# A change to a kernel

A Trainium2 kernel in Tile. Each change is traced through the code before it is run; then its result is given, and at the end why.

## The inputs

From the reference program:

~~~python
D_MODEL = 1024
BATCH = 1
SEQ = 1024
DEPTH = 1
DEC_BATCH = 1
DEC_SEQ = 64
PAST_LEN = 256
CHUNK = 64
GLA_HEADS = 4
GLA_DK = 32
GLA_DV = 64
GLA_RANK = 16
GLA_TAU = 16.0
S5_GROUPS = 16
S5_CH = 16
S5_STATE = 64
S5_DT_MIN = 0.001
S5_DT_MAX = 0.1
FOX_HEADS = 8
FOX_HD = 64
FOX_BIAS_INIT = 4.0
Q_BLOCK = 128
MEM_TOKENS = 256
MEM_HEADS = 4
MEM_HD = 256
D_FF = 2816
CONV_W = 3
LN_EPS = 1e-5
DN_ALPHA = (2 * DEPTH) ** 0.25
DN_BETA = (8 * DEPTH) ** -0.25
GLA_W = GLA_HEADS * GLA_DV
S5_W = S5_GROUPS * S5_CH
FOX_W = FOX_HEADS * FOX_HD
MIX_W = GLA_W + S5_W + FOX_W
IN_SPLITS = (GLA_HEADS * GLA_DK, GLA_HEADS * GLA_DK, GLA_W, GLA_W, GLA_RANK, S5_W, FOX_W, FOX_W, FOX_W, FOX_HEADS)
IN_COL_SCALE = (1.0, 1.0, DN_BETA, 1.0, 1.0, 1.0, 1.0, 1.0, DN_BETA, 1.0)
N_IN = sum(IN_SPLITS)
kernel_name = 'hybrid_gla_s5_fox_streaming_encoder_step'
_first_inputs = setup_inputs
_narrow_inputs = setup_inputs
~~~

The reference program's inputs, by name, type and shape:

~~~text
x_prompt: float32 [1, 1024, 1024]
x_sample: float32 [1, 64, 1024]
mem_prompt: float32 [1, 256, 1024]
state_gla: float32 [1, 1, 4, 32, 64]
state_s5_re: float32 [1, 1, 16, 64]
state_s5_im: float32 [1, 1, 16, 64]
cache_fox_k: float32 [1, 1, 256, 8, 64]
cache_fox_v: float32 [1, 1, 256, 8, 64]
cache_fox_logf: float32 [1, 1, 256, 8]
cache_mem_k: float32 [1, 1, 256, 4, 256]
cache_mem_v: float32 [1, 1, 256, 4, 256]
state_ffn_conv: float32 [1, 1, 2, 5632]
ln_in_g: float32 [1024]
ln_in_b: float32 [1024]
w_in: float32 [1, 1024, 2584]
gla_w_a2: float32 [1, 16, 128]
gla_b_a: float32 [1, 128]
gla_norm_g: float32 [1, 64]
s5_lam_re: float32 [1, 16, 64]
s5_lam_im: float32 [1, 16, 64]
s5_log_dt: float32 [1, 16, 64]
s5_b_re: float32 [1, 16, 64, 16]
s5_b_im: float32 [1, 16, 64, 16]
s5_c_re: float32 [1, 16, 16, 64]
s5_c_im: float32 [1, 16, 16, 64]
s5_d: float32 [1, 256]
s5_w_glu: float32 [1, 256, 256]
s5_b_glu: float32 [1, 256]
fox_b_f: float32 [1, 8]
w_mix_out: float32 [1, 1024, 1024]
ln1_g: float32 [1, 1024]
ln1_b: float32 [1, 1024]
mem_w_q: float32 [1, 1024, 1024]
mem_w_k: float32 [1, 1024, 1024]
mem_w_v: float32 [1, 1024, 1024]
mem_w_o: float32 [1, 1024, 1024]
ln2_g: float32 [1, 1024]
ln2_b: float32 [1, 1024]
ffn_w_up: float32 [1, 1024, 5632]
ffn_conv_w: float32 [1, 3, 5632]
ffn_conv_b: float32 [1, 5632]
ffn_w_down: float32 [1, 2816, 1024]
ln3_g: float32 [1, 1024]
ln3_b: float32 [1, 1024]
~~~

## The kernel

This version passes the check below. Parts that the changes do not touch are left out, as marked.

~~~python
import math
from contextlib import ExitStack
import concourse.bass as bass
import concourse.tile as tile
from concourse import mybir
from concourse._compat import with_exitstack
from concourse.masks import make_identity
F32 = mybir.dt.float32
F32R = mybir.dt.float32r
BF16 = mybir.dt.bfloat16
I32 = mybir.dt.int32
U8 = mybir.dt.uint8
# ... lines 13 to 15 left out
ADD, SUB, MUL, MIN, MAX = ALU.add, ALU.subtract, ALU.mult, ALU.min, ALU.max
T = 1088
TP = 1024
NT = 9
KD = 8
DFF = 2816
NF = DFF // 128
EXT = 1092
# ... lines 24 to 32 left out
class Arena:
    def __init__(self, ap):
        self.ap = ap
        self.pos = 0
        self.size = ap.shape[1]
# ... lines 38 to 51 left out
def hybrid_layer(ctx: ExitStack, tc: tile.TileContext, I, O):
    nc = tc.nc
    V, S, G, PE, SY = nc.vector, nc.scalar, nc.gpsimd, nc.tensor, nc.sync
    mem = ctx.enter_context(tc.tile_pool(name="mem", bufs=1))
    psum = ctx.enter_context(tc.tile_pool(name="psum", bufs=1, space=bass.MemoryType.PSUM))
    dram = ctx.enter_context(tc.tile_pool(name="dram", bufs=1, space=bass.MemoryType.DRAM))
    def region(tag, cols, dtype, name):
        return mem.tile([128, cols], dtype, tag=tag, name=name)
    def psd(name="psd"):
        return psum.tile([128, 2, 512], F32, tag="D", name=name, bufs=2)
    def pst(name="pst"):
        return psum.tile([128, 512], F32, tag="T", name=name, bufs=2)
    turn = [0]
    def pse(name="pse", tag=None):
        turn[0] ^= 1
        return psum.tile([128, 512], F32, tag=tag or "EF"[turn[0]], name=name)
    def slot(shape, dtype, name):
        return mem.tile(shape, dtype, tag="sp", name=name, bufs=4)
    def small(shape, name, dtype=F32, bufs=2):
        return mem.tile(shape, dtype, tag=name, name=name, bufs=bufs)
    ident = mem.tile([128, 128], F32, tag="ident", name="ident")
    make_identity(nc, ident)
    identb = mem.tile([128, 128], BF16, tag="identb", name="identb")
    V.tensor_copy(out=identb, in_=ident)
    maskb = mem.tile([128, 128], BF16, tag="maskb", name="maskb")
    G.memset(maskb, 0.0)
    G.affine_select(out=maskb, in_=maskb, pattern=[[-1, 128]], compare_op=ALU.is_ge, fill=NEG, base=0,
                    channel_multiplier=1)
    gmask = mem.tile([128, 128], U8, tag="gmask", name="gmask")
    gmf = mem.tile([128, 128], F32, tag="misc", name="gmf")
    G.memset(gmf, 1.0)
    G.affine_select(out=gmf, in_=gmf, pattern=[[1, 128]], compare_op=ALU.is_ge, fill=0.0, base=0, channel_multiplier=-1)
    G.memset(gmf[0:64, 64:128], 0.0)
    V.tensor_copy(out=gmask, in_=gmf)
    mhalf = mem.tile([128, 8], F32, tag="mhalf", name="mhalf")
    G.memset(mhalf, -0.5)
    def split_weights(src, n, name, eng=None):
        raw = mem.tile([128, 1024], F32, tag="raw", name=name + "_raw", bufs=2)
        hi = mem.tile([128, 1024], F32R, tag="whi", name=name + "_hi", bufs=4)
        lo = mem.tile([128, 1024], F32R, tag="wlo", name=name + "_lo", bufs=4)
        SY.dma_start(out=raw[:, :n], in_=src)
        S.activation(out=hi[:, :n], in_=raw[:, :n], func=AF.Copy)
        (eng or G).tensor_tensor(out=lo[:, :n], in0=raw[:, :n], in1=hi[:, :n].bitcast(F32), op=SUB)
        return hi, lo
    def rstd_of(v, n, name):
        y = small([128, n], name + "_y")[0:v.shape[0]]
        G.tensor_scalar(out=y, in0=v, scalar1=EPS, scalar2=None, op0=ADD)
        G.tensor_tensor(out=y, in0=y, in1=mhalf[0:v.shape[0], 0:n], op=ALU.pow)
        return y
    def load_ln(g, b):
        t = mem.tile([128, 2, 1024], F32, tag="lnw", name="lnw")
        SY.dma_start(out=t[:, 0, :], in_=g.partition_broadcast(128))
        SY.dma_start(out=t[:, 1, :], in_=b.partition_broadcast(128))
        return t[:, 0, :], t[:, 1, :]
    def mean_var(x, acc):
        mv = small([128, 2], "ln_mv")
        if acc:
            V.tensor_scalar(out=mv[:, 0:1], in0=acc[0], scalar1=-1.0 / 32768, scalar2=None, op0=MUL)
            S.activation(out=acc[1], in_=x, func=AF.Square, scale=1.0 / 32, bias=mv[:, 0:1], accum_out=mv[:, 1:2])
        else:
            st = small([128, 2, 6], "ln_st")
            for c in range(2):
                V.bn_stats(out=st[:, c, :], in_=x[:, 512 * c:512 * c + 512])
            V.bn_aggr(out=mv, in_=st)
        return mv
    def layer_norm(x, lnw, mul=None, acc=None):
        mv = mean_var(x, acc)
        y = rstd_of(mv[:, 1:2], 1, "ln")
        nb = small([128, 1], "ln_nb")
        G.tensor_scalar(out=nb, in0=mv[:, 0:1], scalar1=y, scalar2=32.0 if acc else -1.0, op0=MUL, op1=MUL)
        S.activation(out=x, in_=x, func=AF.Identity, scale=y, bias=nb)
        c = mul or 0
        if c:
            G.tensor_tensor(out=x[:, 0:c], in0=x[:, 0:c], in1=lnw[0][:, 0:c], op=MUL)
        V.tensor_tensor(out=x[:, c:], in0=x[:, c:], in1=lnw[0][:, c:], op=MUL)
        G.tensor_tensor(out=x, in0=x, in1=lnw[1], op=ADD)
    def last_norm(x, lnw, store, sums=None, st=None):
        m = x.shape[0]
        mv = small([128, 2], "ln_mv")[0:m]
# ... lines 131 to 151 left out
    def to_features(x, hi, lo, pos, m, wide=False):
# ... lines 153 to 160 left out
    PASSES = ((0, 0), (0, 1), (1, 0))
# ... lines 162 to 172 left out
        ps = psd("ps_a")
# ... lines 174 to 182 left out
    R1, R2, R3, R4, R5 = "R1", "R2", "R3", "R4", "R5"
    def token_rows(name):
        a, b = region(R4, 5120, F32, name + "a"), region(R5, 4608, F32, name + "b")
        return [a[:, 1024 * i:1024 * i + 1024] for i in range(5)] + [b[:, 1024 * i:1024 * i + 1024] for i in range(4)], b[:, 4096:4608]
# ... lines 187 to 214 left out
        st = slot([128, 512], F32, "fv_st")
        S.activation(out=st[0:m], in_=ps[0:m], func=AF.Copy)
        S.dma_start(out=out_rows(fvo, i), in_=st[0:m])
# ... lines 218 to 223 left out
        SY.dma_start(out=memx[i], in_=I["mem_prompt"][0, 128 * i:128 * i + 128, :])
# ... lines 225 to 247 left out
    def load_x(i, after=None):
# ... lines 249 to 251 left out
        SY.dma_start(out=xr[i][0:m], in_=I["x_prompt"][0, t0:t0 + m, :] if i < 8 else I["x_sample"][0])
# ... lines 253 to 270 left out
        S.dma_start(out=hd[128 * i:128 * i + 128, :], in_=xr[i])
# ... lines 272 to 274 left out
        S.activation(out=xst[:, :, z, :], in_=xs[z][:, :, TP:T].bitcast(F32), func=AF.Copy)
# ... lines 276 to 289 left out
    def a_tiles(src, xs, todo):
        ws = [split_weights(src[i], 1024, "wa") for i, _ in todo]
# ... lines 292 to 297 left out
        st = slot([128, 8, 68], F32, "su_st")
# ... lines 299 to 318 left out
    def q_evac(p, last=False):
        def st(name):
            if last:
                return mem.tile([128, 2, 272], F32R, tag="raw", name=name, bufs=2)
# ... lines 323 to 333 left out
    SY.dma_start(out=foxb, in_=I["fox_b_f"][0].partition_broadcast(128))
    s5_0 = ln1.pos
    def b1_evac(ps, i, t0, m):
        S.activation(out=gv[0:m, i, :], in_=ps[0:m, 0:256], func=AF.Copy)
        V.tensor_tensor(out=FG[0:m, i, 0:8], in0=ps[0:m, 256:264], in1=foxb[0:m], op=ADD)
        V.tensor_copy(out=FG[0:m, i, 32:48], in_=ps[0:m, 264:280])
    def b2_evac(ps, i, t0, m):
        S.activation(out=go[0:m, i, :], in_=ps[0:m, 0:256], func=AF.Copy)
    fko = [O["fox_k_p"].rearrange("a b t h d -> (a b t) (h d)"), O["fox_k_s"].rearrange("a b t h d -> (a b t) (h d)")]
    def fk_evac(ps, i, t0, m):
        st = slot([128, 512], F32, "fk_st")
        if m < 128:
            V.memset(st, 0.0)
        S.activation(out=st[0:m], in_=ps[0:m], func=AF.Copy)
        S.dma_start(out=out_rows(fko, i), in_=st[0:m])
# ... lines 349 to 352 left out
        S.activation(out=hl[:, 0, :, 0:m], in_=pt[:, :, 0:m], func=AF.Copy)
        V.tensor_tensor(out=hl[:, 1, :, 0:m], in0=pt[:, :, 0:m], in1=hl[:, 0, :, 0:m].bitcast(F32), op=SUB)
# ... lines 355 to 359 left out
        SY.dma_start(out=U[16 * (7 - j):16 * (8 - j)], in_=suD.rearrange("(g c) j n -> c j g n", c=16)[:, j])
# ... lines 361 to 363 left out
    SY.dma_start(out=spar, in_=I["s5_par"].rearrange("p (a g) -> p a g", a=4))
    bxy = a3(4, 16, 16)
    SY.dma_start(out=bxy, in_=I["s5_bc"].rearrange("p (a g c) -> p a g c", a=4, g=16))
# ... lines 367 to 379 left out
    SY.dma_start(out=dcol, in_=I["s5_dT"])
    bglu = ln1(2)
    SY.dma_start(out=bglu, in_=I["s5_bg"])
    V.tensor_scalar(out=bglu, in0=bglu, scalar1=0.5, scalar2=None, op0=MUL)
    V.tensor_tensor(out=DI, in0=bc(ident[0:16, 0:16], 1, 16), in1=bc(dcol, 2, 16), op=MUL)
# ... lines 385 to 387 left out
        V.tensor_scalar(out=k, in0=x, scalar1=-87.0, scalar2=88.0, op0=MAX, op1=MIN)
        V.tensor_scalar(out=w, in0=k, scalar1=1.4426950408889634, scalar2=MAGIC, op0=MUL, op1=ADD)
        V.tensor_scalar(out=w, in0=w, scalar1=MAGIC, scalar2=None, op0=SUB)
        V.scalar_tensor_tensor(out=r, in0=w, scalar=-0.693359375, in1=k, op0=MUL, op1=ADD)
        V.scalar_tensor_tensor(out=r, in0=w, scalar=2.12194440e-4, in1=r, op0=MUL, op1=ADD)
        V.tensor_scalar(out=p, in0=r, scalar1=1.9875691500e-4, scalar2=None, op0=MUL)
        for c in (1.3981999507e-3, 8.3334519073e-3, 4.1665795894e-2, 1.6666665459e-1, 5.0000001201e-1, 1.0):
            V.scalar_tensor_tensor(out=p, in0=p, scalar=c, in1=r, op0=ADD, op1=MUL)
        V.tensor_scalar(out=w.bitcast(I32), in0=w, scalar1=127.0, scalar2=8388608.0, op0=ADD, op1=MUL)
        V.scalar_tensor_tensor(out=out, in0=p, scalar=1.0, in1=w, op0=ADD, op1=MUL)
    def sincos(sn, cs, x, n):
        k, r, z, a, b, j, f, d = (tmp(n) for _ in range(8))
        V.tensor_scalar(out=k, in0=x, scalar1=2.0 / math.pi, scalar2=MAGIC, op0=MUL, op1=ADD)
        V.tensor_scalar(out=k, in0=k, scalar1=MAGIC, scalar2=None, op0=SUB)
        V.scalar_tensor_tensor(out=r, in0=k, scalar=-1.5703125, in1=x, op0=MUL, op1=ADD)
        V.scalar_tensor_tensor(out=r, in0=k, scalar=-4.837512969970703125e-4, in1=r, op0=MUL, op1=ADD)
        V.scalar_tensor_tensor(out=r, in0=k, scalar=-7.549789948768648e-8, in1=r, op0=MUL, op1=ADD)
        V.tensor_tensor(out=z, in0=r, in1=r, op=MUL)
        V.tensor_scalar(out=a, in0=z, scalar1=-1.9515295891e-4, scalar2=None, op0=MUL)
        for c in (8.3321608736e-3, -1.6666654611e-1):
            V.scalar_tensor_tensor(out=a, in0=a, scalar=c, in1=z, op0=ADD, op1=MUL)
        V.scalar_tensor_tensor(out=a, in0=a, scalar=1.0, in1=r, op0=ADD, op1=MUL)
        V.tensor_scalar(out=b, in0=z, scalar1=2.443315711809948e-5, scalar2=None, op0=MUL)
        for c in (-1.388731625493765e-3, 4.166664568298827e-2, -0.5):
            V.scalar_tensor_tensor(out=b, in0=b, scalar=c, in1=z, op0=ADD, op1=MUL)
        V.tensor_scalar(out=b, in0=b, scalar1=1.0, scalar2=None, op0=ADD)
        V.tensor_scalar(out=f, in0=k, scalar1=0.25, scalar2=-0.375, op0=MUL, op1=ADD)
        V.tensor_scalar(out=f, in0=f, scalar1=MAGIC, scalar2=None, op0=ADD)
        V.tensor_scalar(out=f, in0=f, scalar1=MAGIC, scalar2=None, op0=SUB)
# ... lines 417 to 435 left out
    SN, CS = ln1(9, 16), ln1(9, 16)
# ... lines 437 to 487 left out
    for qd in range(4):
# ... lines 489 to 500 left out
        for lv in range(1, 8):
            m = 1 << (lv - 1)
            wc, ws = (bc(t[:, lv, gs], 2, m) for t in (CS, SN))
# ... lines 504 to 585 left out
    for mt in range(2):
        for l0, nl in ((0, 3), (3, 3), (6, 2)):
# ... lines 588 to 591 left out
            S.activation(out=sg[:, l0:l0 + nl, :].rearrange("p l n -> p (l n)"), in_=ps, func=AF.Tanh,
                         bias=bglu[:, mt:mt + 1], scale=0.5)
# ... lines 594 to 609 left out
    u1, LA, u2, u3 = a3(T), a3(T), a3(T), a3(T)
# ... lines 611 to 697 left out
    def gla_front(i):
        t0, m = token_tile(i)
        ts = slice(t0, t0 + m)
# ... lines 701 to 703 left out
        for h in range(4):
            hs = slice(32 * h, 32 * h + 32)
# ... lines 706 to 708 left out
        PE.matmul(sc[0:m, 0:4 * m], lhsT=gk[:, ts], rhs=qb[:, :, 0:m], start=True, stop=True)
        V.copy_predicated(out=scm[0:m, :, 0:m], mask=bc(gmask[0:m, 0:m], 1, 4),
                          data=sc[0:m, 0:4 * m].rearrange("p (h l) -> p h l", h=4))
        po = pse("gl_o")
# ... lines 713 to 721 left out
    def gla_back(i0):
        n = min(2, NT - i0)
# ... lines 724 to 726 left out
        S.activation(out=sq, in_=gg, func=AF.Tanh, scale=0.5)
# ... lines 728 to 730 left out
        S.activation(out=sq, in_=og, func=AF.Square, scale=0.125)
        ss = small([128, 8], "gl_ss")[:, 0:4 * n]
        V.tensor_reduce(out=ss, in_=sq.rearrange("p i (h e) -> p (i h) e", h=4), axis=AX.X, op=ADD)
        rs = rstd_of(ss, 4 * n, "gl")
# ... lines 735 to 737 left out
        pt = pse("gl_t").rearrange("p (a t) -> p a t", a=2)
        for i in range(n):
            for a in range(2):
                PE.transpose(pt[:, a, 128 * i:128 * i + 128], og[:, i, 128 * a:128 * a + 128], ident)
        S.activation(out=OT[:, :, 0:W], in_=pt[:, :, 0:W], func=AF.Copy)
        S.dma_start(out=mixD.rearrange("(a p) t -> p a t", p=128)[:, 0:2, t0:t0 + W], in_=OT[:, :, 0:W])
    for i in range(NT):
# ... lines 745 to 749 left out
    def fox_tiles(p):
        if p % 2 == 1:
            return [r2[:, s, 0:1024] for s in range(6)]
        sp = [slot([128, 1024], F32R, "fxk") for _ in range(4)]
        if p == 0:
            return sp + [mem.tile([128, 1024], F32R, tag="whi", name="fxk", bufs=4) for _ in range(2)]
        return sp + [r2[:, 6, 0:1024], r2[:, 7, 0:1024]]
    def fox_load(p, t6):
        for z in range(2):
            h = 2 * p + z
            rows = slice(64 * h, 64 * h + 64)
            for dst, a, b in zip(t6[z::2], (qk[0], qk[2], qk[3]), (qk[1], qk[2], qk[3])):
                SY.dma_start(out=dst[0:64].bitcast(F32), in_=a[rows, 0:TP])
                SY.dma_start(out=dst[64:128].bitcast(F32), in_=b[rows, 0:TP])
# ... lines 764 to 769 left out
    mixT = region(R3, KD * EXT, F32, "mixT")[:, :KD * T].rearrange("p (k t) -> p k t", k=KD)
    a4 = Arena(region(R4, 5120, F32, "fxs"))
    a5 = Arena(region(R5, 4608, F32, "fxt"))
    le = a5(16, 64)
    def fox_sample():
# ... lines 775 to 782 left out
        SY.dma_start(out=Vc, in_=I["cache_fv"].rearrange("(i p) c -> p i c", p=128))
        SY.dma_start(out=Vn[0:64], in_=fvo[1])
        SY.dma_start(out=KC, in_=I["cache_fk"].rearrange("p (h m) -> p h m", h=8))
        fsv = FsD.rearrange("(a z) n -> z a n", z=2)
        for z in range(2):
            SY.dma_start(out=SF[64 * z:64 * z + 64], in_=fsv[z].partition_broadcast(64))
            V.tensor_copy(out=smask[64 * z:64 * z + 64], in_=maskb[0:64, 0:64])
            for j, src in enumerate((qk[z], qk[2], qk[3])):
                SY.dma_start(out=q3[j][64 * z:64 * z + 64], in_=src.rearrange("(h d) t -> d h t", d=64)[:, :, TP:T])
# ... lines 792 to 794 left out
        for p in range(4):
            P, PT = PS[p % 2], PTS[p % 2]
            s = pse("fs_s", "E")
# ... lines 798 to 803 left out
            mn, l = small([128, 1], "fx_mn", bufs=4), small([128, 1], "fs_l", bufs=2)
            V.tensor_tensor_reduce(out=P[:, 0:320], in0=s[:, 0:320], in1=SF[:, p, :], scale=1.0, scalar=3.0e38, op0=ADD,
                                   op1=MIN, accum_out=mn)
            S.activation(out=P[:, 0:320], in_=P[:, 0:320], func=AF.Exp, bias=mn, scale=-1.0, accum_out=l)
            V.reciprocal(out=l, in_=l)
            V.tensor_scalar(out=P[:, 0:320], in0=P[:, 0:320], scalar1=l, scalar2=None, op0=MUL)
            ps = pse("fs_t", "E").rearrange("p (k c) -> p k c", k=4)
            for k in range(3):
                PE.transpose(ps[:, k, :], P[:, 128 * k:128 * k + 128], ident)
            V.tensor_copy(out=PT, in_=ps[:, 0:3, :])
            o = pse("fs_o", "E")
# ... lines 815 to 819 left out
            V.tensor_copy(out=mixT[:, 4 + p, TP:T], in_=o[:, 0:64])
            if p < 3:
                yield
    r1 = region(R1, KD * EXT, F32, "fx1")
    Vs = [r1[:, 1024 * j:1024 * j + 1024].rearrange("p (i c) -> p i c", i=8) for j in range(2)]
    Pr = [r1[:, 2048 + 1024 * j:3072 + 1024 * j] for j in range(4)]
    r2 = region(R2, KD * EXT, F32R, "fx2").rearrange("p (s c) -> p s c", s=8)
    fbs = [fb0, r1[:, 6144:8192].rearrange("p (z n) -> p z n", z=2)]
    for p in range(4):
# ... lines 829 to 839 left out
        l = small([128, 16], "fx_l", bufs=2)
        for i in range(8):
# ... lines 842 to 848 left out
            qs = slice(128 * i, 128 * i + 128)
            pts = []
            for z in range(2):
                P = Pr[(2 * i + z) % 4]
                s = psd("fx_s")
                for c in range(npc):
                    ks = slice(w * c, w * c + w)
# ... lines 856 to 860 left out
                mn = small([128, 1], "fx_mn", bufs=4)
                v = P[:, 0:n].rearrange("p (c k) -> p c k", c=npc)
                V.tensor_tensor_reduce(out=v, in0=s[:, 0:npc, 0:w], in1=fb[:, z, 0:n].rearrange("p (c k) -> p c k", c=npc),
                                       scale=1.0, scalar=3.0e38, op0=ADD, op1=MIN, accum_out=mn)
                S.activation(out=P[:, 0:n], in_=P[:, 0:n], func=AF.Exp, bias=mn, scale=-1.0,
                             accum_out=l[:, 2 * i + z:2 * i + z + 1])
                pt = mem.tile([128, 1024], F32, tag="wlo", name="fx_pt", bufs=4).rearrange("p (k c) -> p k c", k=8)
                for k0 in range(0, i + 1, 4):
                    nk = min(4, i + 1 - k0)
                    ps = pst("fx_t").rearrange("p (k c) -> p k c", k=4)
                    for k in range(nk):
                        PE.transpose(ps[:, k, :], P[:, 128 * (k0 + k):128 * (k0 + k) + 128], ident)
# ... lines 873 to 876 left out
                pts.append(pt)
            o = pse("fx_po", "F")
# ... lines 879 to 881 left out
                              rhs=pts[z][:, k, :], start=k == 0, stop=k == i)
            S.activation(out=mixT[:, 4 + p, qs], in_=o[:, 0:128], func=AF.Copy)
        V.reciprocal(out=l, in_=l)
        V.tensor_copy(out=le, in_=bc(l, 2, 64))
        for j in range(2):
            ps = pse("fx_rl", "F")
            for i in range(4):
                PE.matmul(ps[:, 128 * i:128 * i + 128], lhsT=le[:, 8 * j + 2 * i:8 * j + 2 * i + 2, :].rearrange("p z d -> p (z d)"),
                          rhs=ident, start=True, stop=True)
            V.tensor_tensor(out=mixT[:, 4 + p, 512 * j:512 * j + 512], in0=mixT[:, 4 + p, 512 * j:512 * j + 512], in1=ps, op=MUL)
# ... lines 892 to 901 stand in the diff
                    st = ring[i % 4] if ring and stage == 0 else slot([128, 1024], F32R, "bo")
                    if i < 8:
                        st = st.rearrange("p (z k c) -> p z k c", z=2, k=4)
                        sh, sl = st[:, 0], st[:, 1]
                    else:
                        st = st[:, 0:512].rearrange("p (k z c) -> p k z c", k=4, z=2)
                        sh, sl = st[:, :, 0, :], st[:, :, 1, :]
                    part = src[:, 4 * stage:4 * stage + 4, t0:t0 + m]
                    S.activation(out=sh, in_=part, func=AF.Copy)
                    G.tensor_tensor(out=sl, in0=part, in1=sh.bitcast(F32), op=SUB)
                    ops.append((i, m, psd("ps_o"), sh, sl, st))
                for u in range(4):
                    w = [x.rearrange("p (c n) -> p c n", c=2) for x in us[u]]
                    for i, m, ps, sh, sl, st in ops:
                        for half in range(2):
                            wk = [x[:, half, :] for x in w]
                            if i < 8:
                                mm3(ps[:, half, :], [sh[:, u, :], sl[:, u, :]], wk, u == 0, u == 3)
                            else:
                                mm2(ps[:, half, :], st[:, u].rearrange("p z c -> p (z c)"), wk, u == 0, u == 3)
                for i, m, ps, sh, sl, st in ops:
                    x = X[i][0:m]
                    ps = ps.rearrange("p a c -> p (a c)")
                    if stage == 0:
                        V.scalar_tensor_tensor(out=x, in0=x, scalar=ALPHA, in1=ps[0:m], op0=MUL, op1=ADD)
                    elif i == 8 or not (wname == 'w_mix'):
                        V.tensor_tensor(out=x, in0=x, in1=ps[0:m], op=ADD)
                    else:
                        sm = small([128, 1], "ln_sm")
                        V.tensor_tensor_reduce(out=x, in0=x, in1=ps, scale=1.0, scalar=0.0, op0=ADD, op1=ADD, accum_out=sm)
                        norm(i, m, (sm, ps))
                        continue
                    if i == 8:
                        V.tensor_tensor(out=x, in0=x, in1=ps[64:128], op=ADD)
                    if stage == 1:
                        norm(i, m)
    def norm_to(X, lnw, hi, lo, pos):
        def f(i, m, acc=None):
            layer_norm(X[i], lnw, mul=None, acc=acc)
            to_features(X[i], hi, lo, pos(i), m)
        return f
    X = token_rows("X")[0]
    for i in range(NT):
        SY.dma_start(out=X[i], in_=hd[128 * i:128 * i + 128, :])
    x1h = region(R1, KD * EXT, F32R, "x1h")[:, :KD * T].rearrange("p (k t) -> p k t", k=KD)
    x1l = region(R2, KD * EXT, F32R, "x1l")[:, :KD * T].rearrange("p (k t) -> p k t", k=KD)
    residual(mixT, "w_mix", X, first=res_weights("w_mix", 0, (G, V)), norm=norm_to(X, load_ln(I["ln1_g"][0], I["ln1_b"][0]), x1h, x1l, lambda i: 128 * i))
    qf = region(R3, KD * EXT, F32, "qf")[:, :KD * T].rearrange("p (k t) -> p k t", k=KD)
    xs = (x1h, x1l)
    def mq_evac(mt):
        def f(ps, half):
            S.activation(out=qf[:, mt, 544 * half:544 * half + 544].rearrange("p (a n) -> p a n", a=2), in_=ps[:, :, 0:272],
                         func=AF.Copy, scale=1.0 / 16)
        return f
    def q_heads(*hs):
        a_tiles(I["w_mq"], xs, [(2 * h + j, mq_evac(2 * h + j)) for h in hs for j in range(2)])
    def softmax(s, P, m, n):
        nm, l = small([128, 2], "m_nm", bufs=4)[0:m, 0:n], small([128, 2], "m_l", bufs=4)[0:m, 0:n]
        V.tensor_reduce(out=nm, in_=s, axis=AX.X, op=MAX, negate=True)
        for i in range(n):
            S.activation(out=P[:, i], in_=s[:, i], func=AF.Exp, bias=nm[:, i:i + 1], scale=1.0, accum_out=l[:, i:i + 1])
# ... lines 963 to 970 left out
    def mem_kv(h, kT, vv):
        cols = slice(256 * h, 256 * h + 256)
        kv = mem.tile([128, 1024], F32, tag="raw", name="kv_p", bufs=2).rearrange("p (a m c) -> p a m c", a=2, m=2)
# ... lines 974 to 976 left out
        pk = pse("m_kt").rearrange("p (d m) -> p d m", d=2)
        for mt in range(2):
            for d in range(2):
                PE.transpose(pk[:, d, 128 * mt:128 * mt + 128], kv[:, 0, mt, 128 * d:128 * d + 128], ident)
        S.activation(out=kT[:, 0], in_=pk, func=AF.Copy)
        V.tensor_tensor(out=kT[:, 1], in0=pk, in1=kT[:, 0].bitcast(F32), op=SUB)
        S.activation(out=vv[:, 0], in_=kv[:, 1], func=AF.Copy)
        G.tensor_tensor(out=vv[:, 1], in0=kv[:, 1], in1=vv[:, 0].bitcast(F32), op=SUB)
        return kT, vv
    def mem_cache(h, kvs):
        cols = slice(256 * h, 256 * h + 256)
        kvs = kvs.rearrange("p (a m c) -> p a m c", a=2, m=2)
        SY.dma_start(out=kvs[:, 0], in_=I["cache_mkT"][cols].rearrange("(m p) c -> p m c", p=128))
        SY.dma_start(out=kvs[:, 1], in_=I["cache_mv"][:, cols].rearrange("(m p) c -> p m c", p=128))
        caches[h] = kvs
    def mem_sample(h):
        kvs = caches[h]
        s = pse("ms_s")
        for d in range(2):
            PE.matmul(s[0:64, 0:256], lhsT=qf[:, 2 * h + d, TP:T], rhs=kvs[:, 0, d, :], start=d == 0, stop=d == 1)
        P = prob()
        softmax(s[0:64, 0:256].rearrange("p (i c) -> p i c", i=1), P[0:64, 0:1], 64, 1)
        pt = pse("ms_t").rearrange("p (m c) -> p m c", m=4)
        for mt in range(2):
            PE.transpose(pt[:, mt, 0:64], P[0:64, 0, 128 * mt:128 * mt + 128], ident[0:64, 0:64])
        pts = mem.tile([128, 2, 64], F32, tag="misc", name="ms_pt")
        V.tensor_copy(out=pts, in_=pt[:, 0:2, 0:64])
        o = pse("ms_o").rearrange("p (d c) -> p d c", d=4)
# ... lines 1005 to 1007 left out
        V.tensor_copy(out=qf[:, 2 * h:2 * h + 2, TP:T], in_=o[:, 0:2, 0:64])
    def mem_attention(h, kT, vv):
        for g in range(4):
            if g == 2:
                mem_sample(h)
            tk = slice(256 * g, 256 * g + 256)
            q2 = slot([128, 2, 2, 256], F32R, "m_q")
            S.activation(out=q2[:, 0], in_=qf[:, 2 * h:2 * h + 2, tk], func=AF.Copy)
            V.tensor_tensor(out=q2[:, 1], in0=qf[:, 2 * h:2 * h + 2, tk], in1=q2[:, 0].bitcast(F32), op=SUB)
            s = pst("m_s").rearrange("p (i c) -> p i c", i=2)
# ... lines 1018 to 1023 left out
            pt = pse("m_pt").rearrange("p (m t) -> p m t", m=2)
            for i in range(2):
                for mt in range(2):
                    PE.transpose(pt[:, mt, 128 * i:128 * i + 128], P[:, i, 128 * mt:128 * mt + 128], ident)
            p2 = p2r[g % 2]
            S.activation(out=p2[:, 0], in_=pt, func=AF.Copy)
            V.tensor_tensor(out=p2[:, 1], in0=pt, in1=p2[:, 0].bitcast(F32), op=SUB)
            o = pse("m_o").rearrange("p (d t) -> p d t", d=2)
            for d in range(2):
                for mt in range(2):
                    mm3(o[:, d, :], [vv[:, z, mt, 128 * d:128 * d + 128] for z in range(2)], [p2[:, z, mt, :] for z in range(2)],
                        mt == 0, mt == 1)
            S.activation(out=qf[:, 2 * h:2 * h + 2, tk], in_=o, func=AF.Copy)
    p2r = [slot([128, 2, 2, 256], F32R, "m_p2") for _ in range(2)]
    def kv_slots():
        return [mem.tile([128, 1024], F32R, tag=t, name="m_kv", bufs=4) for t in ("whi", "wlo")]
    q_heads(0, 1)
    kv = [mem_kv(0, *kv_slots())]
    m_p = mem.tile([128, 2, 1024], F32, tag="lnw", name="m_p")
# ... lines 1043 to 1045 left out
    kv.append(mem_kv(1, *kv_slots()))
    mem_attention(0, *kv[0])
    q_heads(3)
    wo = res_weights("w_mo", 0)
    mkv = region(R2, KD * EXT, F32R, "m_kvr")
    mcr = region(R1, 2048, F32, "m_cr")
    mem_cache(1, m_p[:, 1, :])
    mem_attention(1, *kv[1])
    for h in (2, 3):
        kv.append(mem_kv(h, *(mkv[:, 2048 * h - 4096 + 1024 * j:2048 * h - 3072 + 1024 * j] for j in range(2))))
        mem_cache(h, mcr[:, 1024 * h - 2048:1024 * h - 1024])
    mem_attention(2, *kv[2])
# ... lines 1058 to 1141 stand in the diff
            for half in range(2):
# ... lines 1143 to 1149 stand in the diff
                    else:
                        mm2(ps, hs[:, 2 * TP:2 * TP + 128], w, j == 0, j == nf - 1)
                x = X[i][0:m, cs]
                adds = [ps[0:m]] + ([ps[64:128]] if i == 8 else [])
                for n, p in enumerate(adds):
                    if first and n == 0:
                        V.scalar_tensor_tensor(out=x, in0=x, scalar=ALPHA, in1=p, op0=MUL, op1=ADD)
                    elif sums is not None and n == len(adds) - 1:
                        V.tensor_tensor_reduce(out=x, in0=x, in1=p, scale=1.0, scalar=0.0, op0=ADD, op1=ADD,
                                               accum_out=sums[:, half:half + 1])
                    else:
                        V.tensor_tensor(out=x, in0=x, in1=p, op=ADD)
                if st is not None:
                    V.bn_stats(out=st[:, half, :], in_=x)
            if last:
                out = O["hp"][0, 128 * i:128 * i + 128, :] if i < 8 else O["hs"][0]
# ... lines 1166 to 1175 stand in the diff
    ("s5_im_p", (1, 1, 16, 64)), ("fox_k_p", (1, 1, 1024, 8, 64)), ("fox_v_p", (1, 1, 1024, 8, 64)),
    ("fox_logf_p", (1, 1, 1024, 8)), ("ffn_conv_p", (1, 1, 2, 5632)), ("mem_k_p", (1, 1, 256, 4, 256)),
    ("mem_v_p", (1, 1, 256, 4, 256)), ("gla_s", (1, 1, 4, 32, 64)), ("s5_re_s", (1, 1, 16, 64)),
    ("s5_im_s", (1, 1, 16, 64)), ("fox_k_s", (1, 1, 64, 8, 64)), ("fox_v_s", (1, 1, 64, 8, 64)),
    ("fox_logf_s", (1, 1, 64, 8)), ("ffn_conv_s", (1, 1, 2, 5632)),
]
def layout(x):
    import numpy as np
    def tiles(w):
        k, n = w.shape
# ... lines 1186 to 1193 left out
    for n in ("x_prompt", "x_sample", "mem_prompt", "ln_in_g", "ln_in_b", "fox_b_f", "ln1_g", "ln1_b", "ln2_g", "ln2_b",
# ... lines 1195 to 1205 left out
    def pg(n):
        return x[n][0].T
# ... lines 1208 to 1212 left out
    a["s5_par"] = np.concatenate([two(pg(n), pg(n)) for n in ("s5_lam_re", "s5_lam_im", "s5_log_dt")]
                                 + [two(x["state_s5_re"][0, 0].T, x["state_s5_im"][0, 0].T)], axis=1)
    a["cache_fk"] = np.tile(x["cache_fox_k"][0, 0].transpose(2, 1, 0).reshape(64, 2048), (2, 1))
    a["cache_fv"] = x["cache_fox_v"].reshape(256, 512)
    a["cache_mkT"] = x["cache_mem_k"].reshape(256, 1024).T
    a["cache_mv"] = x["cache_mem_v"].reshape(256, 1024)
    a["w_mix"] = rows(x["w_mix_out"][0])
    a["w_mo"] = rows(x["mem_w_o"][0])
    a["w_mq"] = tiles(x["mem_w_q"][0])
    a["w_up"] = tiles(x["ffn_w_up"][0])
    a["w_dn"] = x["ffn_w_down"][0]
    a["ffn_par"] = np.concatenate([x["ffn_conv_w"][0], x["ffn_conv_b"], x["state_ffn_conv"][0, 0]]).reshape(6, 44, 128).transpose(2, 0, 1).reshape(128, 264)
# ... lines 1225 to 1229 left out
    a["fox_logf_c"] = x["cache_fox_logf"][0, 0].T
    a["s5_dT"] = x["s5_d"][0].reshape(16, 16).T
    a["s5_bg"] = x["s5_b_glu"][0].reshape(2, 128).T
    a["s5_wg"] = rows(x["s5_w_glu"][0])
    return {k: np.ascontiguousarray(v) for k, v in a.items()}
def kernel(**inputs):
# ... lines 1236 to 1240 left out
    I = {k: nc.dram_tensor("in_" + k, v.shape, mybir.dt.from_np(v.dtype), kind="ExternalInput").ap() for k, v in arrays.items()}
    O = {k: nc.dram_tensor("out_" + k, s, F32, kind="ExternalOutput").ap() for k, s in _OUTS}
    with tile.TileContext(nc, schedule_with_timeline_sim=True) as tc:
        hybrid_layer(tc, I, O)
    r = run_bass_kernel_spmd(nc, [{"in_" + k: v for k, v in arrays.items()}], core_ids=[0])
    return tuple(r.results[0]["out_" + k] for k, _ in _OUTS)
~~~

## The check

Each version is built for the chip and then run in the instruction-level simulator with its race detector on. The run must end, and the outputs must be finite and agree with the reference within bounds. A version can fail by a data race, a semaphore race, a deadlock, NaN or inf, wrong values, a read of memory that it has not written, or a refusal by the build. The simulator fills memory that was never written with NaN and refuses most reads of bytes that still belong to an earlier tile. Tile gives a tile its slot at its first write; tiles of one tag take their slots in the order in which the code first writes them, while other ready work may be reordered; a deadlock over slots is found when the kernel is built.

## Change 1, to the kernel above

~~~diff
--- before.py
+++ after.py
@@ -892,10 +892,10 @@
     def res_weights(wname, stage, eng=(None, None)):
         return [split_weights(I[wname][:, 4096 * stage + 1024 * u:4096 * stage + 1024 * u + 1024], 1024, "wo", eng[u // 2])
                 for u in range(4)]
-    def residual(src, wname, X, ring=None, norm=None, first=None):
+    def residual(src, wname, X, ring=None, norm=None, first=None, groups=[[i] for i in range(7)] + [[7, 8]]):
         for stage in range(2):
             us = first if first and stage == 0 else res_weights(wname, stage)
-            for grp in [[i] for i in range(7)] + [[7, 8]]:
+            for grp in groups:
                 ops = []
                 for i in grp:
                     t0, m = token_tile(i)
@@ -1058,84 +1058,242 @@
     mem_attention(3, *kv[3])
     oT = qf
     ring = [mkv[:, 4096 + 1024 * j:5120 + 1024 * j] for j in range(4)]
-    lnw2 = []
-    x2l = None
-    def norm2(i, m, acc=None):
-        nonlocal x2l
-        if i == 0:
-            x2l = region(R2, KD * EXT, F32R, "x2l").rearrange("p (k t) -> p k t", k=KD)
-            lnw2.append(load_ln(I["ln2_g"][0], I["ln2_b"][0]))
-            for t in (x2h, x2l):
-                for c in (0, TP + 2):
-                    G.memset(t[:, :, c:c + 2].bitcast(F32), 0.0)
-        norm_to(X, lnw2[0], x2h, x2l, lambda i: 128 * i + 2 if i < 8 else TP + 4)(i, m, acc)
-    x2h = region(R1, KD * EXT, F32R, "x2h").rearrange("p (k t) -> p k t", k=KD)
-    residual(oT, "w_mo", X, ring, norm2, wo)
+    x2d = dram.tile([NT * 128, 1024], F32, name="x2d")
+    hD = [dram.tile([128, T], F32, name=f"hD{f}") for f in range(NF)]
+    H2 = T // 2
+    B = {}
+    def quads(t, n):
+        return t[:, 0:4 * H2 * n].rearrange("p (a k c) -> p a k c", a=n, k=4)
+    def split_block(n, c, ehi, elo):
+        src, (hi, lo) = B["f" + n], B[n]
+        if ehi is S:
+            S.activation(out=hi[:, :, c], in_=src[:, :, c], func=AF.Copy)
+        else:
+            ehi.tensor_copy(out=hi[:, :, c], in_=src[:, :, c])
+        elo.tensor_tensor(out=lo[:, :, c], in0=src[:, :, c], in1=hi[:, :, c].bitcast(F32), op=SUB)
+    def combine(out, a, op, b, c):
+        V.tensor_tensor(out=B["f" + out][:, :, c], in0=B["f" + a][:, :, c], in1=B["f" + b][:, :, c], op=op)
+    P0, P1 = slice(0, 256), slice(256, H2)
+    def norm2(i, m):
+        x = X[i]
+        if i == 8:
+            x2 = quads(region(R1, KD * EXT, F32, "x2T"), 4)
+            B["fA11"], B["fA12"], B["fA21"], B["park"] = (x2[:, j] for j in range(4))
+            B["fS1"], B["fS2"] = B["fA21"], B["fA11"]
+            h = quads(region(R2, KD * EXT, F32R, "x2A"), 4)
+            B["A11"], B["A12"] = (h[:, 0], h[:, 1]), (h[:, 2], h[:, 3])
+            B["ln"] = load_ln(I["ln2_g"][0], I["ln2_b"][0])
+        if i == 7:
+            h = quads(region(R3, KD * EXT, F32R, "x2B"), 4)
+            B["S3"], B["S1"] = (h[:, 0], h[:, 1]), (h[:, 2], h[:, 3])
+            split_block("S3", P0, S, G)
+            split_block("S1", P0, S, G)
+            combine("S4", "A12", SUB, "S2", P0)
+            mv = mean_var(x, None)
+            y = rstd_of(mv[:, 1:2], 1, "ln")
+            for j in range(2):
+                h = slice(512 * j, 512 * j + 512)
+                V.scalar_tensor_tensor(out=x[:, h], in0=x[:, h], scalar=mv[:, 0:1], in1=B["ln"][0][:, h], op0=SUB, op1=MUL)
+            for j in range(2):
+                h = slice(512 * j, 512 * j + 512)
+                V.scalar_tensor_tensor(out=x[:, h], in0=x[:, h], scalar=y, in1=B["ln"][1][:, h], op0=MUL, op1=ADD)
+        else:
+            layer_norm(x, B["ln"])
+        S.dma_start(out=x2d[128 * i:128 * i + 128, :], in_=x)
+        vs = []
+        for j in range(2):
+            vs.append(pse("ps_tr").rearrange("p (k c) -> p k c", k=4))
+            for k in range(4):
+                PE.transpose(vs[j][:, k, :], x[:, 512 * j + 128 * k:512 * j + 128 * k + 128], ident)
+        if i == 4:
+            r4 = region(R4, 5120, F32, "x2C")
+            B["fA22"] = quads(r4, 1)[:, 0]
+            B["fS3"] = B["fS4"] = quads(r4[:, 2 * EXT:], 1)[:, 0]
+            B["u"] = r4[:, 0:4 * EXT].rearrange("p (b z n) -> p b z n", b=2, z=2)
+            B["s1"] = r4[:, 4 * EXT:4 * EXT + H2].rearrange("p (c n) -> p c n", c=2)
+            G.tensor_copy(out=B["fA22"][:, :, 512:H2], in_=B["park"][:, :, 512:H2])
+        for j, v in enumerate(vs):
+            if i < 8:
+                S.activation(out=B[("fA11", "fA12", "fA21", "fA22")[2 * (i // 4) + j]][:, :, 128 * (i % 4):128 * (i % 4) + 128],
+                             in_=v, func=AF.Copy)
+            else:
+                for t in range(2):
+                    S.activation(out=B[("fA11", "fA12", "fA21", "park")[2 * t + j]][:, :, 512:H2],
+                                 in_=v[:, :, 32 * t:32 * t + 32], func=AF.Copy)
+        if i == 1:
+            split_block("A11", P0, S, V)
+        elif i == 2:
+            split_block("A12", P0, V, V)
+        elif i == 3:
+            split_block("A11", P1, S, V)
+        elif i == 4:
+            split_block("A12", P1, V, V)
+        elif i == 5:
+            combine("S3", "A11", SUB, "A21", P0)
+            combine("S1", "A21", ADD, "A22", P0)
+        elif i == 6:
+            combine("S2", "S1", SUB, "A11", P0)
+        elif i == 7:
+            combine("S3", "A11", SUB, "A21", P1)
+            combine("S1", "A21", ADD, "A22", P1)
+            split_block("S3", P1, S, V)
+            combine("S2", "S1", SUB, "A11", P1)
+            split_block("S1", P1, S, V)
+            combine("S4", "A12", SUB, "S2", P1)
+            B["S2"] = tuple(quads(region(R5, 4608, F32R, "x2D"), 2)[:, j] for j in range(2))
+            split_block("S2", P0, S, G)
+            split_block("S2", P1, S, V)
+            h = quads(region(R1, KD * EXT, F32R, "x2E"), 4)
+            B["A22"], B["S4"] = (h[:, 0], h[:, 1]), (h[:, 2], h[:, 3])
+            for n in ("A22", "S4"):
+                split_block(n, P0, S, G)
+                split_block(n, P1, S, V)
+    residual(oT, "w_mo", X, ring, norm2, wo, [[8, 0]] + [[i] for i in range(1, 8)])
     NM = 2 * NF
     cst = Arena(mem.tile([128, 2048], F32, tag="lnw", name="ffp"))
-    fp, fix, cv = cst(6, NM), cst(NM, 2), cst(2, 2, NM)
-    SY.dma_start(out=fp, in_=I["ffn_par"].rearrange("p (a m) -> p a m", a=6))
-    cw = [fp[:, j] for j in range(3)]
-    cb = fp[:, 3]
-    V.tensor_tensor(out=fix[:, :, 0], in0=cw[0], in1=fp[:, 4], op=MUL)
-    V.tensor_tensor(out=fix[:, :, 1], in0=cw[1], in1=fp[:, 5], op=MUL)
-    V.tensor_tensor(out=fix[:, :, 0], in0=fix[:, :, 0], in1=fix[:, :, 1], op=ADD)
-    V.tensor_tensor(out=fix[:, :, 1], in0=cw[0], in1=fp[:, 5], op=MUL)
-    hb = region(R3, KD * EXT, F32R, "hb").rearrange("p (s t) -> p s t", s=4)
-    x2 = (x2h, x2l)
-    def up_mm(out, w, c0, n):
-        for k in range(KD):
-            for q, (i, j) in enumerate(PASSES):
-                for a, c in enumerate(c0):
-                    PE.matmul(out[:, a, 0:n], lhsT=w[i][:, k, :], rhs=x2[j][:, k, c:c + n],
-                              start=k == 0 and q == 0, stop=k == KD - 1 and q == 2)
-    def conv(out, ps, n, m):
-        S.activation(out=out, in_=ps[:, :, 2:2 + n], func=AF.Identity, scale=cw[2][:, m:m + 1], bias=cb[:, m:m + 1])
-        for j in (1, 0):
-            V.scalar_tensor_tensor(out=out, in0=ps[:, :, j:j + n], scalar=cw[j][:, m:m + 1], in1=out, op0=MUL, op1=ADD)
-    def up(f):
-        y2 = slot([128, 2, 322], F32, "y2")
-        ms = (f, f + NF)
-        ws = [[u.rearrange("p (k c) -> p k c", k=KD) for u in split_weights(I["w_up"][m], 1024, "wu")] for m in ms]
-        y = []
-        for w, m in zip(ws, ms):
-            ps = psd("ps_u")
-            up_mm(ps, w, (0, 384), 386)
-            y.append(slot([128, 2, 384], F32, "y01"))
-            conv(y[-1], ps, 384, m)
-        for z, (w, m) in enumerate(zip(ws, ms)):
-            p2 = pst("ps_u2").unsqueeze(1)
-            up_mm(p2, w, (768,), 324)
-            conv(y2[:, z:z + 1, :], p2, 322, m)
-            V.tensor_tensor(out=y2[:, z, 258:260], in0=y2[:, z, 258:260], in1=fix[:, m, :], op=ADD)
-            S.activation(out=cv[:, :, :, m], in_=p2[:, 0, 256:388].rearrange("p (a b) -> p a b", a=2)[:, :, 0:2], func=AF.Copy)
-        hs = hb[:, f % 4]
-        hm, ht = hs[:, 0:2 * TP].rearrange("p (z t) -> p z t", z=2), hs[:, 2 * TP:2 * TP + 128].rearrange("p (z t) -> p z t", z=2)
-        for ya, yg, parts in ((y[0].rearrange("p a n -> p (a n)"), y[1].rearrange("p a n -> p (a n)"), ((hm[:, :, 0:768], 0, 768),)),
-                              (y2[:, 0, :], y2[:, 1, :], ((hm[:, :, 768:TP], 0, 256), (ht, 258, 64)))):
-            S.activation(out=ya, in_=ya, func=AF.Gelu_apprx_tanh)
-            V.tensor_tensor(out=ya, in0=ya, in1=yg, op=MUL)
-            for dst, c, n in parts:
-                S.activation(out=dst[:, 0], in_=ya[:, c:c + n], func=AF.Copy)
-                G.tensor_tensor(out=dst[:, 1], in0=ya[:, c:c + n], in1=dst[:, 0].bitcast(F32), op=SUB)
-    ORDER = (0, 8, 1, 2, 3, 4, 5, 6, 7)
+    par, cv, U2, U3 = cst(6, NM), cst(2, 2, NM), cst(2, H2 // 2), cst(2, H2 // 2)
+    SY.dma_start(out=par, in_=I["ffn_par"].rearrange("p (a m) -> p a m", a=6))
+    cw = [par[:, j] for j in range(3)]
+    cb = par[:, 3]
+    ub = B["u"]
+    def pairs(tag, n, dtypes):
+        ts = [mem.tile([128, 1024], d, tag=tag, name="wu_" + tag, bufs=n) for d in dtypes]
+        return [t[:, 512 * j:512 * j + 512] for t in ts for j in range(2)]
+    wr, wh, wl = pairs("raw", 2, 2 * [F32]), pairs("whi", 4, 4 * [F32R]), pairs("wlo", 4, 3 * [F32R] + [F32])
+    RAW = dict(B11=wr[0], T2=wr[0], B12=wr[1], T1=wr[1], B22=wr[2], B21=wr[3], T3=wl[6], T4=wl[7])
+    WU = dict(zip(("B11", "T3", "B21", "T2", "T1", "T4"), zip(wh[0:6], wl[0:6])))
+    WU["B22"] = wh[6], wh[7]
+    OPER = dict(P1=("A11", "B11"), P2=("A12", "B21"), P3=("S4", "B22"), P4=("A22", "T4"), P5=("S1", "T1"), P6=("S2", "T2"),
+                P7=("S3", "T3"))
+    def up_weights(f):
+        for n, m, h in (("B11", f, 0), ("B12", f + NF, 0), ("B22", f + NF, 1), ("B21", f, 1)):
+            SY.dma_start(out=RAW[n], in_=I["w_up"][m][:, 512 * h:512 * h + 512])
+        def sub(out, a, b):
+            V.tensor_tensor(out=RAW[out], in0=RAW[a], in1=RAW[b], op=SUB)
+        def split(n, eng=G):
+            S.activation(out=WU[n][0], in_=RAW[n], func=AF.Copy)
+            eng.tensor_tensor(out=WU[n][1], in0=RAW[n], in1=WU[n][0].bitcast(F32), op=SUB)
+        sub("T3", "B22", "B12")
+        sub("T1", "B12", "B11")
+        split("B11")
+        sub("T2", "B22", "T1")
+        sub("T4", "B21", "T2")
+        split("T2", V)
+        for n in ("T3", "T1", "B21", "T4", "B22"):
+            split(n)
+    class Up:
+        def __init__(self, f):
+            self.f, self.ps, self.u = f, {}, ub[:, f % 2]
+            up_weights(f)
+        def edges(self):
+            G.memset(self.u[:, :, 0:2], 0.0)
+            G.tensor_copy(out=self.u[:, :, TP + 2:TP + 4], in_=par[:, 4:6, self.f:self.f + NF + 1:NF].rearrange("p b z -> p z b"))
+        def mm(self, n, slot, start):
+            if start:
+                if slot in "ab":
+                    t = psd("u_" + slot)
+                    self.ps[slot] = [t[:, c, 0:H2 // 2] for c in range(2)], t[:, :, 0:H2 // 2]
+                elif slot == "c":
+                    self.ps[slot] = [pst("u_c")[:, 0:H2 // 2] for c in range(2)], None
+                else:
+                    self.ps[slot] = [pse("u_d", t)[:, 0:H2 // 2] for t in "EF"], None
+            x, w = OPER[n]
+            x, w = B[x], [t.rearrange("p (k c) -> p k c", k=4) for t in WU[w]]
+            for k in range(4):
+                for q, (i, j) in enumerate(PASSES):
+                    for c in range(2):
+                        PE.matmul(self.ps[slot][0][c], lhsT=w[i][:, k, :], rhs=x[j][:, k, 272 * c:272 * c + 272],
+                                  start=start and k == 0 and q == 0, stop=k == 3 and q == 2, skip_group_check=True)
+        def put(self, z, t, src, add=None):
+            for c, d, n in ((0, 2 + 512 * t, 272), (1, 274 + 512 * t, 240), (1, TP + 4 + 32 * t, 32)):
+                o = 240 if n == 32 else 0
+                a, dst = src[c][:, o:o + n], self.u[:, z, d:d + n]
+                if add is None:
+                    S.activation(out=dst, in_=a, func=AF.Copy)
+                else:
+                    V.tensor_tensor(out=dst, in0=add[:, c, o:o + n], in1=a, op=ADD)
+        def p1(self):
+            self.mm("P1", "a", True)
+        def keep(self):
+            S.activation(out=B["s1"], in_=self.ps["a"][1], func=AF.Copy)
+        def p2(self, put=True):
+            self.mm("P2", "a", False)
+            if put:
+                self.edges()
+                self.put(0, 0, self.ps["a"][0])
+        def p6(self):
+            self.mm("P6", "b", True)
+            V.tensor_tensor(out=U2, in0=B["s1"], in1=self.ps["b"][1], op=ADD)
+        def p7(self, done=True):
+            self.mm("P7", "c", True)
+            if done:
+                self.u3()
+        def u3(self):
+            for c in range(2):
+                V.tensor_tensor(out=U3[:, c, :], in0=U2[:, c, :], in1=self.ps["c"][0][c], op=ADD)
+        def p5(self, done=True):
+            self.mm("P5", "d", True)
+            if done:
+                self.put(1, 1, self.ps["d"][0], U3)
+        def p4(self):
+            self.mm("P4", "c", False)
+            self.put(0, 1, self.ps["c"][0], U2)
+            self.y = [self.conv(0)]
+        def p3(self):
+            self.mm("P3", "d", False)
+            self.put(1, 0, self.ps["d"][0], U2)
+            f, y = self.f, self.y + [self.conv(1)]
+            h, hs = y[0][0], y[0][1]
+            for a, g in zip(y[0], y[1]):
+                S.activation(out=a, in_=a, func=AF.Gelu_apprx_tanh)
+                V.tensor_tensor(out=a, in0=a, in1=g, op=MUL)
+            S.dma_start(out=hD[f][:, 0:TP], in_=h)
+            S.dma_start(out=hD[f][:, TP:T], in_=hs)
+        def conv(self, z):
+            m = self.f + NF * z
+            if z == 0:
+                self.ys = mem.tile([128, 2, 64], F32, tag="misc", name="ys")
+            y = slot([128, TP], F32, "y"), self.ys[:, z, :]
+            u = self.u[:, z]
+            for out, c, n in ((y[0], 0, TP), (y[1], TP + 2, 64)):
+                S.activation(out=out, in_=u[:, c + 2:c + 2 + n], func=AF.Identity, scale=cw[2][:, m:m + 1], bias=cb[:, m:m + 1])
+                for j in (1, 0):
+                    V.scalar_tensor_tensor(out=out, in0=u[:, c + j:c + j + n], scalar=cw[j][:, m:m + 1], in1=out, op0=MUL, op1=ADD)
+            for a, c in ((0, TP), (1, TP + 66)):
+                G.tensor_copy(out=cv[:, a, :, m], in_=u[:, c:c + 2])
+            return y
+    hb = []
+    hst = cst(4, 64)
+    def load_h(f):
+        if f % 4 == 0 and f < 8:
+            t = region((R2, R3)[f // 4], KD * EXT, F32R, "hb").rearrange("p (s t) -> p s t", s=4)
+            hb.extend(t[:, s] for s in range(4))
+        t = hb[f % 8]
+        for raw, hi, lo, c, n in ((slot([128, TP], F32, "h_raw"), 0, TP, 0, TP), (hst[:, f % 4, :], 2 * TP, 2 * TP + 64, TP, 64)):
+            SY.dma_start(out=raw, in_=hD[f][:, c:c + n])
+            S.activation(out=t[:, hi:hi + n], in_=raw, func=AF.Copy)
+            G.tensor_tensor(out=t[:, lo:lo + n], in0=raw, in1=t[:, hi:hi + n].bitcast(F32), op=SUB)
     def conv_states():
         for z, n in enumerate(("p", "s")):
             ps = pst("cv_t")
             PE.transpose(ps[0:2 * NM, 0:128], cv[:, z].rearrange("p r m -> p (r m)"), ident)
-            st = cst(128, parts=2 * NM)
+            st = small([128, 128], "misc", bufs=1)[0:2 * NM]
             S.activation(out=st, in_=ps[0:2 * NM, 0:128], func=AF.Copy)
             SY.dma_start(out=O["ffn_conv_" + n].rearrange("a b r (m c) -> (a b r m) c", c=128), in_=st)
     def down(f0, nf, first, last=False):
-        ws = [split_weights(I["w_dn"][128 * f:128 * f + 128, :], 1024, "wd") for f in range(f0, f0 + nf)]
+        ws = []
+        for f in range(f0, f0 + nf):
+            load_h(f)
+            ws.append(split_weights(I["w_dn"][128 * f:128 * f + 128, :], 1024, "wd"))
         if last:
             lnw = [mem.tile([128, 1024], F32, tag="raw", name="ln3", bufs=2) for _ in range(2)]
             for t, n in zip(lnw, ("ln3_g", "ln3_b")):
                 SY.dma_start(out=t, in_=I[n][0].partition_broadcast(128))
-        for i in ORDER:
+        order = (5, 6, 7, 8, 0, 1, 2, 3, 4) if first else (0, 8, 1, 2, 3, 4, 5, 6, 7)
+        for i in order:
             t0, m = token_tile(i)
             sums = st = None
-            if last and i == ORDER[-1]:
+            if last and i == order[-1]:
                 st = small([128, 2, 6], "ln_st")
             elif last:
                 sums = small([128, 2], "ln_sums")[0:m]
@@ -1143,7 +1301,7 @@
                 ps = pse("ps_d")
                 cs = slice(512 * half, 512 * half + 512)
                 for j in range(nf):
-                    hs = hb[:, (f0 + j) % 4]
+                    hs = hb[(f0 + j) % 8]
                     w = [u[:, cs] for u in ws[j]]
                     if i < 8:
                         mm3(ps, [hs[:, TP * z + t0:TP * z + t0 + 128] for z in range(2)], w, j == 0, j == nf - 1)
@@ -1166,10 +1324,43 @@
                 last_norm(X[i][0:m], lnw, lambda h: SY.dma_start(out=out[:, h], in_=X[i][0:m, h]), sums, st)
                 if i == 1:
                     conv_states()
-    for f in range(NF):
-        up(f)
-        if f % 2 == 0 and 2 <= f < NF - 3:
-            down(f - 2, 2, f == 2)
+    u = Up(0)
+    u.p1()
+    u.keep()
+    u.p2(False)
+    early = slot([128, 2, H2 // 2], F32, "u_early")
+    S.activation(out=early, in_=u.ps["a"][1], func=AF.Copy)
+    u.p7(False)
+    u.p5(False)
+    u.p6()
+    u.u3()
+    u.edges()
+    u.put(0, 0, [early[:, c] for c in range(2)])
+    u.put(1, 1, u.ps["d"][0], U3)
+    u.p4()
+    u.p3()
+    for f in range(1, NF):
+        u = Up(f)
+        u.p1()
+        u.keep()
+        if f == NF - 1:
+            u.p7(False)
+            u.p2()
+            u.p6()
+            u.u3()
+            u.p5()
+        else:
+            u.p6()
+            u.p7()
+            u.p5()
+            u.p2()
+        u.p4()
+        u.p3()
+    X = token_rows("X2")[0]
+    for i in (5, 6, 7, 8, 0, 1, 2, 3, 4):
+        SY.dma_start(out=X[i], in_=x2d[128 * i:128 * i + 128, :])
+    for f in range(0, NF - 4, 2):
+        down(f, 2, f == 0)
     down(NF - 4, 4, False, True)
 _OUTS = [
     ("hp", (1, 1024, 1024)), ("hs", (1, 64, 1024)), ("gla_p", (1, 1, 4, 32, 64)), ("s5_re_p", (1, 1, 16, 64)),
~~~

### Trace

1. The hunks in order.
- `residual` gains `groups`, defaulting to the old list `[[0]]..[[6]],[[7, 8]]`. It touches the per-group operand buffers and the `D` PSUM tag.
- `norm2` is rewritten. It touches regions R1 to R5, `lnw`, PSUM E/F and the new DRAM tiles `x2d` and `hD`. The call is now `residual(oT, "w_mo", X, ring, norm2, wo, [[8, 0]] + [[i] for i in range(1, 8)])`.
- The up-projection becomes a seven-product scheme (`Up`). It touches tags raw/whi/wlo, PSUM D/T/E/F, `cst`, and `u` and `s1` in R4.
- `load_h` refills `hb` in R2 and R3 from `hD`. `conv_states` takes its staging from `misc`.
- `down` gets its own order and eight `hb` entries. The driver at the end reloads X from `x2d`.

2. `residual`, operand buffers. Per group the code first runs `for i in grp:`, containing `st = ring[i % 4] if ring and stage == 0 else slot(...)`, `S.activation(out=sh, ...)`, `G.tensor_tensor(out=sl, ...)` and `ops.append(...)`. Only after that loop comes `for u in range(4):` with the matmuls over `ops`. So all members of a group must hold distinct `st` at once. With the old list the one pair was 7 and 8: `7 % 4 = 3`, `8 % 4 = 0`, so distinct. With the new list the pair is 8 and 0: `8 % 4 = 0` and `0 % 4 = 0`. Do both land in `ring[0]`, that is `mkv[:, 4096:5120]`?

3. Following stage 0, group `[8, 0]`. `ring` is a list of four views and is passed, and `stage == 0`, so the ring branch is taken for both.
- i=8: `st[:, 0:512]` viewed as (k=4, z=2, c=64). Columns 128u to 128u+63 receive the high part and 128u+64 to 128u+127 the low part of sample tokens 1024..1087.
- i=0: the same 1024 columns viewed as (z=2, k=4, c=128). Columns 0..511 receive the high part of tokens 0..127, columns 512..1023 the low part.

The second write is traced before any matmul of i=8. Both are views of one tile `mkv`, so Tile sees a write after a write and orders it. No slot change occurs, so nothing is refused and no race remains. The matmul for i=8 is traced afterwards and is ordered behind the later write.

4. What i=8 then computes. `mm2(ps[:, half, :], st[:, u].rearrange("p z c -> p (z c)"), wk, ...)` reads columns 128u..128u+127, which now hold the high part of tokens 0..127. PSUM rows 0..63 therefore hold the product for tokens 0..63 and rows 64..127 that for tokens 64..127. The evacuation does `x = ALPHA * x + ps[0:m]` with m=64, then for i=8 adds `ps[64:128]`. Sample token t gets the contribution of prompt token t plus that of prompt token t+64 for the first four feature blocks, in place of its own. These are finite numbers, written memory and legal shapes. Tile 0 itself is correct, since its write is the last one.

5. Does stage 1 repair it? In stage 1 `st` comes from `slot(...)` with four buffers, so 8 and 0 are separate there, and that stage only adds feature blocks 4..7. The error stays in X[8], goes through layer norm into `x2d` and the blocks' columns 512:544, and reaches `hs` and `ffn_conv_s`. This is not a rounding effect. The other groups are singletons, and their reuse of a ring entry at i and i+4 is ordered by the tile's history.

6. `norm2` regions, could these stop the build first?
- R1 at i=8 follows `mcr`'s last read in `mem_attention(3, ...)`.
- R2 is first written at i=1 of stage 1, after every ring read of stage 0.
- R3 at i=7 follows the last `src` split, since group `[7]` is last.
- R4 at i=4 follows the DMA and transposes of X[4], and X[0..3] are done. R5 at i=7 follows X[7]'s transposes.
- R1 "x2E" comes after `split_block("S2", ...)` and S4's combine, the last readers of x2T.

No cycle over slots appears here.

7. Block arithmetic. At i=5, S3 = A11-A21 is formed before S1 overwrites `fA21`. At i=6, S2 overwrites `fA11`, whose P0 was split at i=1. At i=7, S3 P0 is split before S4 overwrites the shared buffer. Sample columns 512:544 are written at i=8, and A22's are parked and copied at i=4. R4 widths: fA22 0..2176, S3/S4 2184..4360, `u` 0..4368, `s1` 4368..4912, within 5120.

8. The products. C11=P1+P2; U2=P1+P6; U3=U2+P7; C21=U3+A22(B21-T2); C22=U3+P5; C12=U2+P5+P3. The `put` calls match these. Accumulation resumes with `start=False` in the same bank where the group's first matmul set the bits; the Trainium skill's PSUM page says a matmul without the first flag adds where the bit is set. The first f and last f orders also compute U2 before `u3`.

9. Banks: D 2×2, T 2, E 1, F 1 give 8. `c` uses both T slots and `d` uses E and F, with one bank per 272-column half, so no start clears another open group.

10. Weights. `T3` is formed before `T1` overwrites B12; `T2` overwrites B11 after `split("B11")`; T4 uses T2 before the next load. `cst` uses 264+176+544+544+256 = 1784 of 2048 columns. `u` edges: 0:2 zeroed, 1026:1028 from `par`, tokens at 2..1025 and 1028..1091; every conv read is covered.

11. `load_h`: each `hb` view has 2184 columns and 2176 are used. The R2 tile is made at f=0 and R3 at f=4, after the block operands' last matmul. X2 rows are reloaded from `x2d`, all nine written. The `hD` tiles carry distinct names.

12. Weighing. The collision at `ring[0]` is certain on every schedule, because Tile preserves the code's write order and the matmuls follow both writes. The remaining hunks close apart from the tag question. The forecast is a run that ends with finite but wrong sample-token outputs (`hs`).

Verdict before the run: it gives wrong values (chance of passing: 4 in 100).

### Result

The version deadlocked.

~~~text
DeadlockException: Deadlock detected!
Tile wd_raw_14212 (needed by I-14215, InstDMACopy from kernel.py::92) is waiting for a slot of tag 'raw' of pool 'mem' (bufs=2); all of that tag's slots are held by wu_raw_8923, wu_raw_8924.
Tile X2a_14193 (needed by I-14199, InstDMACopy from kernel.py::1361) is waiting for a slot of tag 'R4' of pool 'mem' (bufs=1); all of that tag's slots are held by x2C_8719.
Tile x2E_8912 (needed by I-8913, InstActivation from kernel.py::1070) is waiting for a slot of tag 'R1' of pool 'mem' (bufs=1); all of that tag's slots are held by x2T_8435.
Tile x2D_8907 (needed by I-8909, InstTensorTensor from kernel.py::1073) is waiting for a slot of tag 'R5' of pool 'mem' (bufs=1); all of that tag's slots are held by x2D_8906.
Tile u_c_9248 (needed by I-9250, InstMatmult from kernel.py::1205) is waiting for a slot of tag 'T' of pool 'psum' (bufs=2); all of that tag's slots are held by u_c_9007, u_c_9008.
Tile u_d_9276 (needed by I-9278, InstMatmult from kernel.py::1205) is waiting for a slot of tag 'E' of pool 'psum' (bufs=1); all of that tag's slots are held by u_d_9033.
Tile u_d_9277 (needed by I-9279, InstMatmult from kernel.py::1205) is waiting for a slot of tag 'F' of pool 'psum' (bufs=1); all of that tag's slots are held by u_d_9034.
If the tiles on a line above must be live at the same time, raise bufs= for their tag or give some of them another tag.
  line 1434, in kernel: with tile.TileContext(nc, schedule_with_timeline_sim=True) as tc:
~~~

## Trying a fix

The fourth line of the message names the fault: `x2D_8907`, tag `R5`, needed from line 1073, waits for the one slot held by `x2D_8906`. In `norm2` at i=7, `tuple(quads(region(R5, ...), 2)[:, j] for j in range(2))` calls `region` once per `j`, giving two tiles. `split_block("S2", P0, S, G)` writes hi into the first and then lo into the second, while the first must live until the last P6 matmul. Those matmuls also need lo. The waits on `R1`, `R4`, `raw`, `T`, `E` and `F` follow. S2 needs one tile, 4352 of 4608 columns; a second buffer would keep one half of each unused. The other `region` calls printed stand outside such loops. Hidden behind it, steps 2 to 4 hold: tiles 8 and 0 share `ring[0]`, so tile 8 needs another entry.

~~~diff
--- before.py
+++ after.py
@@ -900,5 +900,5 @@
                 for i in grp:
                     t0, m = token_tile(i)
-                    st = ring[i % 4] if ring and stage == 0 else slot([128, 1024], F32R, "bo")
+                    st = ring[i % 4 if i < 8 else 3] if ring and stage == 0 else slot([128, 1024], F32R, "bo")
                     if i < 8:
                         st = st.rearrange("p (z k c) -> p z k c", z=2, k=4)
@@ -1141,5 +1141,6 @@
             split_block("S1", P1, S, V)
             combine("S4", "A12", SUB, "S2", P1)
-            B["S2"] = tuple(quads(region(R5, 4608, F32R, "x2D"), 2)[:, j] for j in range(2))
+            h = quads(region(R5, 4608, F32R, "x2D"), 2)
+            B["S2"] = h[:, 0], h[:, 1]
             split_block("S2", P0, S, G)
             split_block("S2", P1, S, V)
~~~

With one R5 tile both halves of S2 are written, x2T is released for x2E, and the products can run and free the later slots. Tile 8 takes `ring[3]`, which is next written for tile 3, after tile 8's matmuls. No space is added. Remaining risks are the default tags of the `hD` tiles, a slot order that the first deadlock hid, and the rounding of the seven-product scheme. The recounted layouts and product sums close, so a pass is more likely than not. Chance of passing: 83 in 100.

The patched version passed the check.

The pass confirms that the two edits together let the build finish and give right outputs; neither was run alone, so the ring hunk is not proven by itself, and the patched version was not run on a chip. It cures the fault and keeps the whole change; only tile 3's ring write now waits for tile 8's matmuls. "The fourth line of the message" is its fifth, the fourth that begins with `Tile`.

## Why change 1 failed

The deciding rule is that a slot is held until every access of its tile is done; the message shows it, since each waiting tile names the tiles that hold its tag's slots. The pending lo subtraction itself reads hi (`in1=hi[:, :, c].bitcast(F32)`), so it waits for a slot that cannot be freed before it has run. In the printed lines of the version before the change, no comprehension makes several tiles in a one-buffer tag.

The shared ring entry is a fault of another kind: writes to one tile are only put in order, so the later one replaces operands not yet used. The old groups never put two members on one entry.

On a chip. The build stops while the instructions are being ordered, so no program exists and nothing reaches a chip.

The trace in hindsight. Step 6 went wrong: "R5 at i=7 follows X[7]'s transposes ... No cycle over slots appears here." It checked only the previous owner of the slot and took the R5 line to make one tile. For R1, R2 and R3 the code binds the result of `quads(region(...), 4)` to a name first, and for R4 it binds the region itself; for R5 the call stands inside the generator.

Steps 2 to 5 stand by the code, but the build stopped first, so their wrong values were never seen. Step 12's forecast rested on them because step 6 had found no cycle. Step 11's chance of a slot deadlock over the `hD` tiles is settled by the pass: those lines are unpatched and brought no deadlock.

The sum of 1784 in step 10 holds: its last term, 256, is `hst`.

To carry over. When a change makes tiles in a pool tag, count how often the allocating call is evaluated, comprehensions included, and check whether more of the resulting tiles must be live at the same time than the tag has buffers. Two tiles of a one-buffer tag that one instruction needs are the plainest case.
